# A change to a kernel

A Trainium2 kernel in raw Bass. Each change is traced through the code before it is run; then its result is given, and at the end why.

## The inputs

From the reference program:

~~~python
D_MODEL = 1024
BATCH = 1
SEQ = 512
DEPTH = 2
GRID_W = 64
CTX_LEN = 256
N_MIXERS = 2
BLK = 128
WINDOW = 128
ROPE_BASE = 10000.0
EPS = 1e-6
NEG_INF = -1e30
A_HEADS = 16
A_KV_HEADS = 4
A_GROUP = A_HEADS // A_KV_HEADS
A_HEAD_DIM = 64
A_WIDTH = A_HEADS * A_HEAD_DIM
A_KV_WIDTH = A_KV_HEADS * A_HEAD_DIM
A_IN = A_WIDTH + 2 * A_KV_WIDTH + A_WIDTH
B_HEADS = 16
B_NOPE = 64
B_ROPE = 32
B_V = 64
B_Q_RANK = 256
B_KV_RANK = 128
B_WIDTH = B_HEADS * B_V
B_IN = B_Q_RANK + B_KV_RANK + B_ROPE + B_WIDTH
CHUNK = 64
HEAD_DIM = 64
ROPE_THETA = 10000.0
A_Q_HEADS = (D_MODEL // 2) // HEAD_DIM
A_KV_HEADS_2 = A_Q_HEADS // 4
A_WINDOW = 128
A_PREV_CHUNKS = A_WINDOW // CHUNK
B_KEY_DIM = 128
B_VAL_DIM = 128
B_HEADS_2 = (D_MODEL // 2) // B_VAL_DIM
B_BLOCK = 32
C_HEADS = D_MODEL // HEAD_DIM
C_PREV_CHUNKS = 8
REL_CLIP = 128
D_FF = 2816
CONV_WIDTH = 3
A_Q_DIM = A_Q_HEADS * HEAD_DIM
A_KV_DIM = A_KV_HEADS_2 * HEAD_DIM
B_QK_DIM = B_HEADS_2 * B_KEY_DIM
ODD_IN = 3 * C_DIM
def setup_inputs(seed=0):
    out = dict(first_inputs(seed))
    for name, value in second_inputs(seed + 1).items():
        if name != "x":
            out[name + "_2"] = value
    return out
def setup_inputs(seed=0):
    import zlib
    import numpy as np
    out = dict(_drawn_inputs(seed))
    spreads = {}
    factors = {'norm_g_0': 4.621,
     'a_sinks_0': 8.0,
     'norm_g_1': 7.003,
     'b_q_norm_1': 8.0,
     'b_kv_norm_1': 4.59,
     'even_sinks_2': 8.0,
     'hgrn_norm_w_2': 3.477,
     'ffn_conv_b_2': 3.54}
    for name, (base, spread) in spreads.items():
        noise = np.random.default_rng([zlib.crc32(name.encode()), seed]).standard_normal(out[name].shape)
        drawn = base * np.exp(spread * noise) if base else spread * noise
        out[name] = __import__('jax').numpy.asarray(drawn.astype(out[name].dtype))
    for name, factor in factors.items():
        out[name] = (out[name] * factor).astype(out[name].dtype)
    return out
~~~

## The kernel

This version passes the check below. Parts that the changes do not touch are left out, as marked.

~~~python
from contextlib import ExitStack
import numpy as np
import concourse.bass as bass
from concourse import mybir
F32 = mybir.dt.float32
BF16 = mybir.dt.bfloat16
F32R = mybir.dt.float32r
U8 = mybir.dt.uint8
U32 = mybir.dt.uint32
ALU = mybir.AluOpType
ACT = mybir.ActivationFunctionType
AX_X = mybir.AxisListType.X
P = 128
D = 1024
KC = D // P
S = 512
C = 256
R = S + C
# ... lines 19 to 24 left out
HD = 64
# ... lines 26 to 44 left out
    def mark(self, *key):
        self.n += 1
        self.values[(self.name, key)] = self.n
        return self.sem, 1
# ... lines 49 to 53 left out
def build(nc, d, out, band_dram, values, final):
    ctx = ExitStack()
    with ctx:
        def sb(name, shape, dt=F32):
            return ctx.enter_context(nc.sbuf_tensor(name, shape, dt))
        def signal(name):
            return Signal(ctx.enter_context(nc.semaphore(name)), name, values, final)
        ps = ctx.enter_context(nc.psum_tensor("ps", [P, 8, 512], F32))
        base = {"free": 0}
        overlays = []
        def over(name, offset, floats, dt=F32):
            with nc.sbuf_tensor("pad_" + name, [P, max(offset, 1)], F32) if offset else ExitStack():
                with nc.sbuf_tensor(name, [P, floats], dt) as t:
                    overlays.append(offset + floats)
                    return t
        AR = 12288
        SQR = AR + 18688
        HH = over("HH", 0, KC * R, F32R)[:, :].rearrange("p (k r) -> p k r", r=R)
# ... lines 72 to 78 stand in the diff
        YT = over("YT", NT * D, NT * D)[:, :].rearrange("p (t c) -> p t c", c=D)
        GROW = over("GROW", 2 * NT * D, D)
        ARENA = over("ARENA", AR, 18688)
        SQ0 = over("SQ0", AR, KC * R)[:, :].rearrange("p (k r) -> p k r", r=R)
        SQ = over("SQ", SQR, 2 * R)[:, :].rearrange("p (a b) -> p a b", b=R)
        ACC = over("ACC", SQR + 2 * R, R)[:, :]
# ... lines 85 to 87 left out
        TMP = over("TMP", SQR, 4 * 512)[:, :].rearrange("p (a b) -> p a b", b=512)
        VR = over("VR", SQR, 4 * P)[:, :].rearrange("p (t c) -> p t c", c=P)
        HM = over("HM", SQR + 512, P)
        MROW = over("MROW", SQR + 3 * 512, 256)
        maskf = over("maskf", SQR + 1024, 512)[:, :]
        def arena_r(name, offset, n, width=S):
            return over(name, AR + offset, n * width, F32R)[:, :].rearrange("p (k r) -> p k r", r=width)
        a_oh, a_ol = arena_r("a_oh", 0, 8, R), arena_r("a_ol", 10752, 8, R)
        e_oh = [arena_r("e_oh0", 0, 4), arena_r("e_oh1", 7680, 4)]
# ... lines 97 to 102 stand in the diff
                over("a_q2_1", SQR, 2 * R, F32R)[:, :].rearrange("p (h r) -> p h r", r=R)]
        e_kh = over("e_kh", PK, 2 * S, F32R)[:, :].rearrange("p (j r) -> p j r", r=S)
        e_kl = arena_r("e_kl", 2048, 2)
        e_q2 = [over(f"e_q2_{i}", PK + (2 + 2 * i) * S, 2 * S, F32R)[:, :].rearrange("p (h r) -> p h r", r=S)
                for i in range(2)]
        o_kh, o_kl, o_q2 = [over(f"o_{n}", PK + 2 * i * S, 2 * S, F32R)[:, :].rearrange("p (b r) -> p b r", r=S)
                            for i, n in enumerate(("kh", "kl", "q2"))]
        o_bh, o_bl = arena_r("o_bh", 13312, 2), arena_r("o_bl", 12288, 2)
        f_h, f_l = arena_r("f_h", 0, 10), arena_r("f_l", 5120, 10)
# ... lines 112 to 117 stand in the diff
        WL = sb("WL", [P, SPLIT, SLOT], F32R)
        COL = sb("COL", [P, 4 * P])
        ROPE = sb("ROPE", [P, 2, 512])
# ... lines 121 to 136 left out
        STAT = sb("STAT", [P, 4, 8])
# ... lines 138 to 144 left out
        def part(a, n):
            return ARENA[:, a:a + n]
# ... lines 147 to 159 left out
        landed = [ctx.enter_context(nc.semaphore(f"landed{i}")) for i in range(RAW)]
        vecs_in = ctx.enter_context(nc.semaphore("vecs_in"))
        consts_in = ctx.enter_context(nc.semaphore("consts_in"))
        ada_in = [ctx.enter_context(nc.semaphore(f"ada_in{i}")) for i in range(4)]
        rows_in = ctx.enter_context(nc.semaphore("rows_in"))
        ext_in = ctx.enter_context(nc.semaphore("ext_in"))
        rope_in = [ctx.enter_context(nc.semaphore(f"rope_in{i}")) for i in range(3)]
        band_in = [ctx.enter_context(nc.semaphore(f"band_in{i}")) for i in range(2)]
        grow_in = ctx.enter_context(nc.semaphore("grow_in"))
        heads_in = ctx.enter_context(nc.semaphore("heads_in"))
        stored = ctx.enter_context(nc.semaphore("stored"))
# ... lines 171 to 202 left out
        for hf in range(2):
# ... lines 204 to 248 left out
        def ahead(act, key, more):
            upto = min(split_at[key] + more, len(split_keys) - 1)
            while split_done[0] <= upto:
# ... lines 252 to 255 left out
                nc.scalar.activation(parts_of(k)[0], raw_slot(k), ACT.Copy).then_inc(*split_hi.mark(k))
# ... lines 257 to 261 left out
        def claim(pe, b, *next_readers):
            for sgn, key in readers[b]:
                pe.wait_ge(*sgn[key])
            readers[b] = list(next_readers)
            return ps[:, b, :]
# ... lines 267 to 271 left out
        def t_bank(key):
            b = TB[turn["t"] % len(TB)]
            turn["t"] += 1
            values[("bank", key)] = b
            return b
        def bank(key):
            return ps[:, values.get(("bank", key), 0), :]
# ... lines 279 to 290 left out
        def sum_squares(pool, st, k, rows):
# ... lines 292 to 296 left out
            nc.gpsimd.tensor_tensor(ACC[:, 0:rows], SQ[:, 0, 0:rows] if k == 1 else ACC[:, 0:rows],
                                    SQ[:, k % 2, 0:rows], ALU.add).then_inc(*summed.mark(st, k))
# ... lines 299 to 339 left out
                        ins = nc.tensor.matmul(ps[32 * j:32 * j + 32, values[("bank", ("ss", "n0", a))], 0:n],
                                               ones[:, 0:32], SQ0[:, 4 * g + j, a:a + n], start=(g == 0), stop=(g == 1))
# ... lines 342 to 354 left out
                ins = nc.tensor.matmul(ps[32 * j:32 * j + 32, values[("bank", ("ss", st))], :], ones[:, 0:32],
                                       TMP[:, j, :], start=(g == 0), stop=(g == 1))
# ... lines 357 to 366 left out
        def late_parts_act(act, st, ready, w):
            for k in range(8):
# ... lines 369 to 373 left out
                nc.scalar.activation(TMP[:, k % 4, :], XC[:, k, 0:S], ACT.Square).then_inc(*squared.mark(st, k))
            act.wait_ge(*statted[st, 7])
            nc.scalar.activation(TMP[:, 0, :], bank(("ss", st)), ACT.Copy).then_inc(*act_out.mark("ss", st))
        def late_root_act(act, st, first):
# ... lines 378 to 382 left out
            nc.scalar.activation(R2B, bank(("rinv", st, 0)), ACT.Copy).then_inc(*act_out.mark("r2", st))
# ... lines 384 to 417 left out
            tl = A["jobs"][r]["tiles"][i]
            n = 2 * (A["at"](r, i) % 2)
            return ps[:, n:n + 2, :].rearrange("p a b -> p (a b)")[:, tl["off"]:tl["off"] + tl["n"] * P]
        def att_scores(pe, A, r, i):
# ... lines 422 to 429 left out
            for c0, w, lhs, rhs in job["tiles"][i]["parts"]:
                c0 += job["tiles"][i]["off"]
# ... lines 432 to 436 left out
            ins.then_inc(*scores_made.mark(A["name"], r, i))
        def att_max(dve, A, r, i):
# ... lines 439 to 441 left out
            dve.wait_ge(*scores_made[A["name"], r, i])
# ... lines 443 to 447 left out
            nc.vector.tensor_scalar(nb, MX[:, t % 4:t % 4 + 1], -A["scale"],
                                    NSINK[:, job["sink"]:job["sink"] + 1], ALU.mult, ALU.min)\
                .then_inc(*max_made.mark(A["name"], r, i))
        def att_exp(act, A, r, i):
# ... lines 452 to 454 left out
            if t >= 4:
                q, j = A["seq"][t - 4]
                act.wait_ge(*turned[A["name"], q, j, len(A["jobs"][q]["tiles"][j]["lots"]) - 1])
            nc.scalar.activation(PB[:, t % 4, 0:job["tiles"][i]["n"] * P], score_span(A, r, i), ACT.Exp,
                                 bias=NB[:, r % 4, i:i + 1], scale=A["scale"], accum_out=SUM[:, r % 4, i:i + 1])\
# ... lines 460 to 473 left out
        def att_spread(pe, A, r):
# ... lines 475 to 478 left out
            for i in range(A["jobs"][r]["nq"]):
                for h in (r - 1, r):
                    p0 = HD * (h % 2)
# ... lines 482 to 495 left out
            for g, (first, blks, eng) in enumerate(A["jobs"][r]["tiles"][i]["lots"]):
# ... lines 497 to 503 left out
        def att_keep(eng_name, A, r, i):
            for g, (first, blks, eng) in enumerate(A["jobs"][r]["tiles"][i]["lots"]):
# ... lines 506 to 517 left out
                else:
                    nc.scalar.activation(dst, src, ACT.Copy).then_inc(*pt_act.mark(*key))
        def att_pv(pe, A, r, q0, q1):
# ... lines 521 to 525 left out
                        for g, (first, blks, eng) in enumerate(A["jobs"][h]["tiles"][i]["lots"]):
                            pe.wait_ge(*(pt_dve if eng == "dve" else pt_act)[A["name"], h, i, g])
            for q in range(q0, q1):
                for h in (r - 1, r):
                    blk, a, z, v = A["jobs"][h]["pv"][q]
                    p0 = HD * (h % 2)
# ... lines 532 to 570 left out
        def att_act(act, A):
            for t in range(A["steps"]):
                r, i = att_at(A, t)
                q, j = att_at(A, t - 2)
                if q is not None:
# ... lines 576 to 585 stand in the diff
                    q = A["spread_at"][t]
                    g = A["gate"](A["jobs"][q])
                    pool.wait_ge(*bc_made[A["name"], q])
# ... lines 589 to 593 left out
        def pair_q_high(act, A, m, hh):
            p0, q2 = HD * hh, A["q2"][m % 2]
            if m >= 2:
                n = A["per"] * (m - 1) - 1
                act.wait_ge(*scores_made[A["name"], n, A["jobs"][n]["nq"] - 1])
            nc.scalar.activation(q2[p0:p0 + HD, hh, :], A["q"][p0:p0 + HD, m, :], ACT.Copy)\
                .then_inc(*act_out.mark("q2", A["name"], m, hh))
        def pair_q_low(dve, A, m, hh):
            p0, q2 = HD * hh, A["q2"][m % 2]
# ... lines 603 to 606 left out
        def pair_k_high(act, A, j):
            nc.scalar.activation(A["kh"][:, j, :], A["k"][:, j, :], ACT.Copy).then_inc(*act_out.mark("kh", A["name"], j))
        def pair_k_low(dve, A, j):
            dve.wait_ge(*act_out["kh", A["name"], j])
            nc.vector.tensor_tensor(A["kl"][:, j, :], A["k"][:, j, :], A["kh"][:, j, :].bitcast(F32), ALU.subtract)\
                .then_inc(*dve_out.mark("kl", A["name"], j))
        def pair_prep(A):
# ... lines 614 to 628 left out
            def wait(pe, r, i):
                if i == 0:
                    m = r // A["per"]
                    pe.wait_ge(*dve_out["q2", A["name"], m, r % 2])
                    pe.wait_ge(*dve_out["kl", A["name"], m // 2])
            A.update({"prep_act": act_step_, "prep_dve": dve_step_, "score_wait": wait})
# ... lines 635 to 660 left out
        swap8 = [i ^ 8 for i in range(32)]
# ... lines 662 to 664 left out
        def rope_products(dve, key, src, cos, sin, n, swap, made=act_out):
            kp = src.shape[0]
            dve.wait_ge(*made[("raw",) + key])
            nc.vector.stream_shuffle(TMP[0:kp, 2, 0:n], src, swap).then_inc(*dve_out.mark("swapped", *key))
            nc.vector.tensor_tensor(TMP[0:kp, 3, 0:n], src, cos, ALU.mult).then_inc(*dve_out.mark("cosed", *key))
            dve.wait_ge(*dve_out[("swapped",) + key])
            nc.vector.tensor_tensor(TMP[0:kp, 2, 0:n], TMP[0:kp, 2, 0:n], sin, ALU.mult)\
                .then_inc(*dve_out.mark("sinned", *key))
        def rope_sum(dve, key, dsts, n):
            dve.wait_ge(*dve_out[("sinned",) + key])
            for dst, p0, p1 in dsts:
                ins = nc.vector.tensor_tensor(dst, TMP[p0:p1, 2, 0:n], TMP[p0:p1, 3, 0:n], ALU.add)
            ins.then_inc(*dve_out.mark("roped", *key))
            dve.wait_ge(*dve_out[("roped",) + key])
        raw = [TMP[:, 0, :], TMP[:, 1, :]]
        raw_user = {}
        a_q = part(0, 6144).rearrange("p (m r) -> p m r", r=R)
        a_k = part(6144, 3072).rearrange("p (j r) -> p j r", r=R)
        a_v = part(9216, 1536).rearrange("p (t n) -> p t n", n=256)
        a_g = part(10752, 6144).rearrange("p (m r) -> p m r", r=R)
        b_v = part(0, 6144).rearrange("p (t n) -> p t n", n=1024)
# ... lines 686 to 695 stand in the diff
        e_qb = part(3584, 2048).rearrange("p (m r) -> p m r", r=S)
        e_f = part(5632, 2048).rearrange("p (m r) -> p m r", r=S)
        e_kk = part(7680, 2048).rearrange("p (m r) -> p m r", r=S)
        e_cum = part(9728, 2048).rearrange("p (m r) -> p m r", r=S)
        e_kd = part(11776, 2048).rearrange("p (m r) -> p m r", r=S)
        e_gb = part(13824, 2048).rearrange("p (m r) -> p m r", r=S)
# ... lines 702 to 715 left out
        def tile(n, parts, lots, off=0):
            return {"n": n, "parts": parts, "lots": lots, "off": off}
        def a_jobs():
            jobs = []
            for m in range(8):
                for seg in ("lat", "ctx"):
                    for hh in range(2):
                        p0, kv = HD * hh, m // 2
                        kh, kl = a_kh[:, kv, :], a_kl[:, kv, :]
                        v = lambda blk: a_v[:, blk, kv * HD:(kv + 1) * HD]
                        tiles = []
# ... lines 727 to 749 left out
        def two_parts(dve, hi, lo, src, done):
            chain(dve, dve_step, nc.vector.tensor_copy(hi, src))
            nc.vector.tensor_tensor(lo, src, hi.bitcast(F32), ALU.subtract).then_inc(*o_made.mark(*done))
# ... lines 753 to 755 left out
        def a_keep(dve, job, r):
            m, seg = job["pair"]
            r0, nr = (0, S) if seg == "lat" else (S, C)
# ... lines 759 to 765 left out
        def a_parts_pool(pool, job):
# ... lines 767 to 769 left out
            r0, nr = (0, S) if seg == "lat" else (S, C)
            g = a_gate(job)
            pool.wait_ge(*dve_out["a scaled", m, seg])
            nc.gpsimd.tensor_copy(a_oh[:, m, r0:r0 + nr], g).then_inc(*pool_out.mark("a high", m, seg))
# ... lines 774 to 802 left out
        def a_fill_dve(dve, t):
# ... lines 804 to 816 left out
            if r < len(fillers):
                key = ("ada",) + fillers[r]
                dve.wait_ge(*grouped[key])
                if fillers[r][2] == 0:
                    if r:
                        dve.wait_ge(*grouped["mods", *fillers[r - KC][:2]])
# ... lines 823 to 827 left out
        ATT_A = pair_prep(finish_att({"name": "A", "jobs": a_jobs(), "scale": HD ** -0.5, "keep_o": a_keep, "parts_pool": a_parts_pool,
# ... lines 829 to 834 left out
                                      "q": a_q, "k": a_k, "q2": a_q2, "kh": a_kh, "kl": a_kl}))
        def b_jobs():
            jobs = []
            for m in range(16):
# ... lines 839 to 847 stand in the diff
            return jobs
        def b_gate(job):
            return b_g[:, job["pair"][0], :]
        def b_keep(dve, job, r):
# ... lines 852 to 896 stand in the diff
                            "score_wait": b_wait})
        def e_jobs():
            jobs = []
            for m in range(4):
                for hh in range(2):
                    p0, kv = HD * hh, m // 2
                    v = lambda blk: e_v[:, blk, kv * HD:(kv + 1) * HD]
                    tiles = []
# ... lines 905 to 928 left out
        def o_jobs():
            jobs = []
            for m in range(16):
                p0 = HD * (m % 2)
                tiles = []
# ... lines 934 to 944 left out
        def o_prep_act(act, m, i):
            p0 = HD * (m % 2)
            o0 = HD - p0
            if i == 0:
                if m >= 2:
                    act.wait_ge(*scores_made["O", m - 2, 3])
# ... lines 951 to 956 left out
        def o_prep_dve(dve, m, i):
            p0 = HD * (m % 2)
# ... lines 959 to 974 left out
        ATT_O = finish_att({"name": "O", "jobs": o_jobs(), "scale": 1.0, "keep_o": o_keep, "score_wait": o_wait,
# ... lines 976 to 1003 left out
        def gpsimd_program(pool):
            pool.dma_start(ROPE[:, :, :], d["k_rope_a"]).then_inc(rope_in[0], 16)
# ... lines 1006 to 1022 left out
            pool.wait_ge(*dve_out["roped", "aq", 7])
            pool.dma_start(ROPE[:, :, :], d["k_rope_b"]).then_inc(rope_in[1], 16)
            for m in range(8):
                split_low(pool, split_keys[split_at["a_o", m] + 2])
                sum_squares(pool, "n1", m, R)
            pool.wait_ge(*x_made["ao", 7, "ctx"])
            pool.dma_start(b_ukv, d["b_w_ukv_1"]).then_inc(heads_in, 16)
# ... lines 1030 to 1036 stand in the diff
            split_low(pool, ("e_gb", 3))
            pool.wait_ge(*o_made["E", (3, "lat")])
            for m in range(8):
                split_low(pool, split_keys[split_at["e_o", m] + 2])
# ... lines 1041 to 1048 left out
            for m in range(16):
                if m >= 2:
                    pool.wait_ge(*scores_made["O", m - 2, 3])
# ... lines 1052 to 1057 left out
                nc.gpsimd.tensor_tensor(o_bl[:, m % 2, :], o_band[:, m % 2, :], o_bh[:, m % 2, :].bitcast(F32),
                                        ALU.subtract).then_inc(*pool_out.mark("band low", m))
# ... lines 1060 to 1071 left out
        def split_low(pool, key):
            while low_done[0] <= split_at[key]:
# ... lines 1074 to 1077 left out
                nc.gpsimd.tensor_tensor(lo, raw_slot(k), hi.bitcast(F32), ALU.subtract).then_inc(*split_lo.mark(k))
# ... lines 1079 to 1081 left out
        def tensor_program(pe):
# ... lines 1083 to 1091 left out
            for t in range(6):
                for hf in range(2):
# ... lines 1094 to 1099 left out
                    ins.then_inc(*x_turned.mark(t, hf))
# ... lines 1101 to 1106 left out
                    ins = nc.tensor.matmul(ps[32 * g:32 * g + 32, values[("bank", "ada0")], :], SIL[:, k, :],
                                           ada0(k)[:, 512 * g:512 * (g + 1)], start=(k == 0), stop=(k == 7))
# ... lines 1109 to 1208 left out
        def mixer_a_pe(pe):
# ... lines 1210 to 1218 left out
            pe.wait_ge(*dve_out["roped", "aq", 7])
            pe.wait_ge(*act_out["ag", 7, "ctx"])
# ... lines 1221 to 1224 left out
        def mixer_b_pe(pe):
# ... lines 1226 to 1230 left out
            for m in range(8):
                lin(pe, "bg", ("b_g", m), m, h_at, LAT, lambda m, s: (act_out, ("bg", m)))
                if m == 1:
                    norm_stats(pe, "nkv", 1, 6, 2)
                    norm_stats(pe, "nq", 2, 4, 1)
                if m == 2:
# ... lines 1237 to 1256 stand in the diff
            for m in range(8):
                lin(pe, "bo", ("b_o", m), m, lambda r0, nr: lambda k: b_g[:, k, r0:r0 + nr], LAT,
                    lambda m, s: (x_made, ("bo", m)), split=False,
                    ready=(lambda k: o_made["B", (k, "lat")]) if m == 0 else None)
        def even_pe(pe):
# ... lines 1262 to 1278 left out
            pe.wait_ge(*dve_out["roped", "eq", 3])
# ... lines 1280 to 1321 left out
                        ins = nc.tensor.matmul(ps[:, values[("bank", ("gd", n, q))], t * P:(t + 1) * P], g_ke[rows, t, :],
                                               e_i[rows, t, n * P:(n + 1) * P], start=True, stop=True,
                                               tile_position=(32 * q, 0))
# ... lines 1325 to 1345 left out
        def turn_y(pe, m):
            b = lin_bank(("yt", m))
            claim(pe, b, (dve_out, ("yt", m)))
            pe.wait_ge(*dve_out["part", 1, 2, m])
# ... lines 1350 to 1352 left out
        def ffn_pe(pe, l):
            before, after = ("s02", "s03") if l == 0 else ("s12", "s13")
            for what, i in ffn_order():
# ... lines 1356 to 1369 left out
                if l == 1 and i == 2:
                    for t in range(NT):
                        for hf in range(2):
# ... lines 1373 to 1377 left out
                            ins.then_inc(*x_turned.mark("out", t, hf))
# ... lines 1379 to 1416 left out
        def scalar_program(act):
# ... lines 1418 to 1464 left out
            nc.scalar.activation(mrow0, bank("ada0"), ACT.Copy).then_inc(*act_out.mark("mrow0"))
# ... lines 1466 to 1468 left out
            for m in range(2):
                copy_out(act, raw[m % 2], ("ak", m, "lat"), ("raw", "ak", m))
                act.wait_ge(*grouped["ak", m, "ctx"])
# ... lines 1472 to 1481 left out
            for m in range(8):
                act.wait_ge(*dve_out["roped", "aq", m - 2] if m >= 2 else dve_out["roped", "ak", m])
# ... lines 1484 to 1491 left out
            act.wait_ge(*dve_out["roped", "aq", 7])
# ... lines 1493 to 1497 left out
            for m in range(8):
                act.wait_ge(*x_made["ao", m, "ctx"])
# ... lines 1500 to 1503 left out
            for s, r0, nr in BOTH:
                copy_out(act, b_ckv[:, r0:r0 + nr], ("ckv", 0, s), ("ckv", s))
            ahead(act, ("b_ckv", 0), 3)
            act.wait_ge(*grouped["kr", 0, "lat"])
# ... lines 1508 to 1516 stand in the diff
                ahead(act, ("b_cq", m), 3)
            act.wait_ge(*dve_out["krs"])
            norm_act(act, "nkv", 1, lambda k: b_ckv, lambda k: act_out["cq", 1], R)
            norm_sqrt(act, "nkv", 1, 6)
            norm_act(act, "nq", 2, lambda k: b_cq[:, k, :], lambda k: act_out["cq", k], S)
            act.wait_ge(*diag_made["nkv"])
            norm_sqrt(act, "nq", 2, 4)
            for m in range(8):
# ... lines 1525 to 1534 stand in the diff
            ahead(act, ("e_f", 0), 2)
            late_parts_act(act, "s00", lambda k: x_made["nf", k], 0)
            ahead(act, ("e_f", 0), 4)
# ... lines 1538 to 1554 left out
            for i in range(2):
                ahead(act, ("e_i", i, 0), 2)
                for t in range(4):
                    copy_out(act, e_i[:, t, i * 256:(i + 1) * 256], (f"ei{i}", t), (f"ei{i}", t),
                             scale=STAT[:, 1, t:t + 1])
# ... lines 1560 to 1608 left out
        def hgrn_act_gates(act):
# ... lines 1610 to 1612 left out
            for n in range(4):
                act.wait_ge(*dve_out["lc", n])
                nc.scalar.activation(e_qb[:, n, :], e_cum[:, n, :], ACT.Exp).then_inc(*act_out.mark("ec", n))
                nc.scalar.activation(e_kd[:, n, :], e_cum[:, n, :], ACT.Exp, scale=-1.0).then_inc(*act_out.mark("enc", n))
# ... lines 1617 to 1630 left out
        def ffn_act(act, l):
# ... lines 1632 to 1639 left out
            def high(m):
# ... lines 1641 to 1643 left out
                nc.scalar.activation(f_h[:, m % 10, :], f_e[:, m % 2, :], ACT.Copy).then_inc(*act_out.mark("fh", l, m))
            for what, i in ffn_order():
# ... lines 1646 to 1650 left out
                else:
# ... lines 1652 to 1656 left out
                    for m in range(8):
                        if i == 2:
                            act.wait_ge(*dve_out["part", l, 2, m])
                            norm_square(act, after, m, y_of[after][:, m, :], S)
                        ahead(act, ("down", l, i, m), 2)
        def vector_program(dve):
# ... lines 1663 to 1681 left out
            nc.vector.tensor_tensor(LB[:, 2, :], l1, LB[:, 0, :], ALU.subtract).then_inc(*dve_out.mark("lbd"))
# ... lines 1683 to 1715 left out
            normed_parts(dve, "n1", 1)
            dve.wait_ge(rope_in[1], 16)
            dve.wait_ge(*act_out["kr", "lat"])
# ... lines 1719 to 1727 stand in the diff
                ins = nc.vector.scalar_tensor_tensor(b_ckv[:, a:a + n], b_ckv[:, a:a + n], col("b_kv_norm_1", 0),
                                                     bank(("rinv", "nkv", a // P))[:, 0:n], ALU.mult, ALU.mult)
            ins.then_inc(*dve_out.mark("ckvn"))
            dve.wait_ge(*rinv_made["nkv", 4])
            norm_recip(dve, "nq", 4)
            dve.wait_ge(*rinv_made["nq", 0])
            for k in range(2):
# ... lines 1735 to 1745 stand in the diff
            dve.wait_ge(*rinv_made["nf", 0])
            for k in range(9):
                if k < 8:
# ... lines 1749 to 1799 left out
        def normed_parts(dve, st, l=None, w=None):
            dve.wait_ge(*rinv_made[st, 0 if l is None else 4])
# ... lines 1802 to 1849 left out
        def even_dve(dve):
# ... lines 1851 to 1866 left out
            for n in range(4):
                dve.wait_ge(*act_out["ef", n])
                nc.vector.tensor_scalar(e_f[:, n, :], e_f[:, n, :], LB[:, 5, n:n + 1], LB[:, 4, n:n + 1],
                                        ALU.mult, ALU.add).then_inc(*dve_out.mark("f0", n))
# ... lines 1871 to 1955 left out
        def ffn_dve(dve, l):
            cw, cb = f"conv_w{l}", "ffn_conv_b_2"
            y = y_of["s03" if l == 0 else "s13"]
            def conv(m):
# ... lines 1960 to 1968 left out
                nc.vector.scalar_tensor_tensor(c[:, 2:S], u[:, 0:S - 2], col(cw, m), c[:, 2:S],
                                               ALU.mult, ALU.add).then_inc(*dve_out.mark("conv", l, m))
# ... lines 1971 to 1975 left out
            def low(m):
                dve.wait_ge(*act_out["fh", l, m])
                nc.vector.tensor_tensor(f_l[:, m % 10, :], f_e[:, m % 2, :], f_h[:, m % 10, :].bitcast(F32),
                                        ALU.subtract).then_inc(*dve_out.mark("fa", l, m))
            for what, i in ffn_order():
# ... lines 1981 to 1991 left out
                for m in range(8):
# ... lines 1993 to 1998 left out
                    else:
                        dve.wait_ge(*dve_out["part", l, i - 1, m])
                        ins = nc.vector.tensor_tensor(y[:, m, :], src, y[:, m, :], ALU.add)
                    ins.then_inc(*dve_out.mark("part", l, i, m))
# ... lines 2003 to 2019 left out
def rope_tables():
    def axial(rot_dim):
# ... lines 2022 to 2027 left out
        return np.cos(ang).T, np.sin(ang).T
    ca, sa = axial(64)
    cb, sb_ = axial(32)
    p = np.arange(P)
    s16 = np.where(p % 32 < 16, -1.0, 1.0)[:, None].astype(np.float32)
    s8 = np.where(np.arange(32) % 16 < 8, -1.0, 1.0)[:, None].astype(np.float32)
# ... lines 2034 to 2042 stand in the diff
    e = np.stack([np.cos(ang)[at], np.sin(ang)[at] * s16], 1).astype(np.float32)
    return a.astype(np.float32), b, e.astype(np.float32)
def constants():
    a, b, e = rope_tables()
    rot = np.zeros((P, 2, P), np.float32)
    r = np.arange(P)
# ... lines 2049 to 2066 left out
def lay_out(inputs):
    a = {n: np.ascontiguousarray(v) for n, v in inputs.items()}
    for n in ("c", "c_ctx", "norm_g_0", "ada_b_0", "norm_g_1", "ada_b_1", "b_q_norm_1", "b_kv_norm_1",
              "final_g", "norm_w_2", "hgrn_lb_logits_2", "hgrn_norm_w_2", "ffn_conv_b_2"):
        a[n] = a[n].reshape(-1, P)
    cols = np.arange(a["even_w_in_2"].shape[2])
# ... lines 2073 to 2078 stand in the diff
    a.update(constants())
    return a
def program(nc, arrays, values, final):
# ... lines 2082 to 2095 left out
~~~

## The check

Each version is built for the chip and then run in the instruction-level simulator with its race detector on. The run must end, and the outputs must be finite and agree with the reference within bounds. A version can fail by a data race, a semaphore race, a deadlock, NaN or inf, wrong values, a read of memory that it has not written, or a refusal by the build. The simulator fills memory that was never written with NaN and refuses most reads of bytes that still belong to an earlier tile.

## Change 1, to the kernel above

~~~diff
--- before.py
+++ after.py
@@ -72,7 +72,6 @@
         HL = over("HL", KC * R, KC * R, F32R)[:, :].rearrange("p (k r) -> p k r", r=R)
         PB = over("PB", 0, 4 * R)[:, :].rearrange("p (t n) -> p t n", n=R)
         PT0, PT1 = [over(f"PT{i}", 4 * R + i * 6 * S, 6 * S)[:, :].rearrange("p (b q) -> p b q", q=S) for i in range(2)]
-        BQ = over("BQ", KC * R + 6 * S, 4 * S)[:, :].rearrange("p (b r) -> p b r", r=S)
         GB = over("GB", 0, 5120)
         ADA = over("ADA", 0, 6 * 2 * D)
         OUTB = over("OUTB", 0, NT * D)
@@ -97,6 +96,9 @@
         e_ol = [arena_r("e_ol0", 9728, 4), arena_r("e_ol1", 11776, 4)]
         o_oh, o_ol = arena_r("o_oh", 0, 8), arena_r("o_ol", 4096, 8)
         PK = KC * R + 6 * S
+        b_qh, b_ql = [over(n, PK + 2 * i * S, 2 * S, F32R)[:, :].rearrange("p (b r) -> p b r", r=S)
+                      for i, n in enumerate(("b_qh", "b_ql"))]
+        b_rh, b_rl = [over(n, PK + (4 + i) * S, S, F32R)[:, :] for i, n in enumerate(("b_rh", "b_rl"))]
         a_kh = over("a_kh", PK, 4 * R, F32R)[:, :].rearrange("p (j r) -> p j r", r=R)
         a_kl = arena_r("a_kl", 6144, 4, R)
         a_q2 = [arena_r("a_q2_0", 16896, 2, R),
@@ -112,6 +114,9 @@
         ctx.enter_context(nc.sbuf_tensor("regions", [P, max(overlays)], F32))
         XC = sb("XC", [P, KC, R])
         raww = sb("raww", [P, RAW, SLOT])
+        with nc.sbuf_tensor("b_kk", [P, 4 * R], F32R) as t:
+            b_kk = t[:, :].rearrange("p (b r) -> p b r", r=R)
+            b_kh, b_kl = b_kk[:, 0:2, :], b_kk[:, 2:4, :]
         WH = sb("WH", [P, SPLIT, SLOT], F32R)
         with nc.sbuf_tensor("PT2", [P, 6 * S], F32) as t:
             PT = [PT0, PT1, t[:, :].rearrange("p (b q) -> p b q", q=S)]
@@ -576,10 +581,10 @@
                     att_keep("act", A, q, j)
                 if r is not None:
                     att_exp(act, A, r, i)
+                if r is not None and "prep_act" in A and r + 1 < len(A["jobs"]):
+                    A["prep_act"](act, r + 1, i)
                 if t in A["spread_at"]:
                     att_spread_keep(act, A, A["spread_at"][t])
-                if r is not None and "prep_act" in A and r + 1 < len(A["jobs"]):
-                    A["prep_act"](act, r + 1, i)
         def att_pool(pool, A):
             for t in range(A["steps"]):
                 if t in A["spread_at"]:
@@ -686,10 +691,10 @@
         b_g = part(6144, 4096).rearrange("p (m r) -> p m r", r=S)
         b_cq = part(10240, 1024).rearrange("p (m r) -> p m r", r=S)
         b_ckv = part(11264, 768)
-        b_k = part(12032, 1536).rearrange("p (b r) -> p b r", r=R)
+        b_kr = b_kraw = part(12032, 768)
+        b_qraw = part(12800, 512)
         b_ukv = part(13568, 2048)
         b_uq = part(15616, 3072).rearrange("p (k n) -> p k n", n=1536)
-        b_raw, b_q = BQ[:, 0:2, :], BQ[:, 2:4, :]
         e_q = part(0, 2048).rearrange("p (m r) -> p m r", r=S)
         e_k = part(2048, 1024).rearrange("p (m r) -> p m r", r=S)
         e_v = part(3072, 512).rearrange("p (t n) -> p t n", n=P)
@@ -839,9 +844,10 @@
                 p0 = HD * (m % 2)
                 tiles = []
                 for i in range(NT):
-                    q = b_q[0:96, m % 2, i * P:(i + 1) * P]
-                    k = b_k[0:96, m % 2, :]
-                    tiles.append(tile(6, [(0, 512, q, k[:, 0:512]), (512, 256, q, k[:, 512:768])],
+                    qh, ql = (b[0:96, m % 2, i * P:(i + 1) * P] for b in (b_qh, b_ql))
+                    kh, kl = (b[0:96, m % 2, :] for b in (b_kh, b_kl))
+                    tiles.append(tile(6, [(a, w, q, k[:, a:a + w]) for a, w in ((0, S), (S, C))
+                                          for q, k in ((qh, kh), (ql, kh), (qh, kl))],
                                       [(0, [0, 1, 2], "dve"), (3, [3, 4, 5], "act")]))
                 pv = [(b, 0, S, b_v[:, b, m * HD:(m + 1) * HD]) for b in range(6)]
                 jobs.append({"nq": NT, "tiles": tiles, "pv": pv, "sink": None, "p0": p0, "pair": (m // 2, "lat")})
@@ -852,45 +858,122 @@
             g = b_gate(job)
             dve.wait_ge(*gated["B", r])
             nc.vector.tensor_tensor(g, ps[:, 7, :], g, ALU.mult).then_inc(*o_made.mark("B", job["pair"]))
-        def b_prep_pe(pe, m, i):
+        def b_keys_up(pe, p, n):
+            a, w = ((0, S), (S, C))[n]
+            b = t_bank(("bk", p, n))
+            claim(pe, b, (act_out, ("kraw", p, n)))
+            nc.tensor.matmul(ps[:, b, 0:w], b_ukv[:, p * P:(p + 1) * P], b_ckv[:, a:a + w],
+                             start=True, stop=True).then_inc(*grouped.mark("bk", p, n))
+        def b_queries_up(pe, p):
+            b = t_bank(("bq", p))
+            claim(pe, b, (act_out, ("qraw", p)))
+            for k in range(2):
+                ins = nc.tensor.matmul(ps[:, b, :], b_uq[:, k, p * P:(p + 1) * P], b_cq[:, k, :],
+                                       start=(k == 0), stop=(k == 1))
+            ins.then_inc(*grouped.mark("bq", p))
+        def b_rope_up(pe, g):
+            b = t_bank(("br", g))
+            claim(pe, b, (act_out, ("raw", "br", g)))
+            for k in range(2):
+                ins = nc.tensor.matmul(ps[:, b, :], b_uq[:, k, 1024 + g * P:1024 + (g + 1) * P], b_cq[:, k, :],
+                                       start=(k == 0), stop=(k == 1))
+            ins.then_inc(*grouped.mark("br", g))
+        def b_keys_raw(act, p, n):
+            a, w = ((0, S), (S, C))[n]
+            act.wait_ge(*grouped["bk", p, n])
+            if p:
+                act.wait_ge(*dve_out["bkl", 2 * p - 1])
+            nc.scalar.activation(b_kraw[:, a:a + w], bank(("bk", p, n))[:, 0:w], ACT.Copy).then_inc(*act_out.mark("kraw", p, n))
+        def b_queries_raw(act, p):
+            act.wait_ge(*grouped["bq", p])
+            if p:
+                act.wait_ge(*dve_out["bql", 2 * p - 1])
+            nc.scalar.activation(b_qraw, bank(("bq", p)), ACT.Copy, scale=96 ** -0.5).then_inc(*act_out.mark("qraw", p))
+        def b_rope_raw(act, g):
+            act.wait_ge(*grouped["br", g])
+            if g:
+                act.wait_ge(*dve_out["brl", g - 1])
+            nc.scalar.activation(raw[1], bank(("br", g)), ACT.Copy, scale=96 ** -0.5)\
+                .then_inc(*act_out.mark("raw", "br", g))
+        def b_rope_high(act, g):
+            act.wait_ge(*dve_out["roped", "br", g])
+            nc.scalar.activation(b_rh, raw[1], ACT.Copy).then_inc(*act_out.mark("brh", g))
+        def b_rope_low(dve, g):
+            dve.wait_ge(*act_out["brh", g])
+            nc.vector.tensor_tensor(b_rl, raw[1], b_rh.bitcast(F32), ALU.subtract).then_inc(*dve_out.mark("brl", g))
+        def b_keys_high(act, h):
+            p0 = HD * (h % 2)
+            act.wait_ge(*act_out["kraw", h // 2, 1])
+            if h >= 2:
+                act.wait_ge(*scores_made["B", h - 2, 3])
+            nc.scalar.activation(b_kh[0:HD, h % 2, :], b_kraw[p0:p0 + HD, :], ACT.Copy).then_inc(*act_out.mark("bkh", h))
+        def b_queries_high(act, h):
+            p0, r0 = HD * (h % 2), 32 * (h % 4)
+            act.wait_ge(*act_out["qraw", h // 2])
+            nc.scalar.activation(b_qh[0:HD, h % 2, :], b_qraw[p0:p0 + HD, :], ACT.Copy).then_inc(*act_out.mark("bqh", h))
+            act.wait_ge(*act_out["brh", h // 4])
+            nc.scalar.activation(b_qh[HD:96, h % 2, :], b_rh[r0:r0 + 32, :].bitcast(F32), ACT.Copy)\
+                .then_inc(*act_out.mark("bqr", h))
+        def b_keys_low(dve, h):
+            p0 = HD * (h % 2)
+            dve.wait_ge(*act_out["bkh", h])
+            nc.vector.tensor_tensor(b_kl[0:HD, h % 2, :], b_kraw[p0:p0 + HD, :], b_kh[0:HD, h % 2, :].bitcast(F32),
+                                    ALU.subtract).then_inc(*dve_out.mark("bkl", h))
+        def b_queries_low(dve, h):
+            p0, r0 = HD * (h % 2), 32 * (h % 4)
+            dve.wait_ge(*act_out["bqh", h])
+            nc.vector.tensor_tensor(b_ql[0:HD, h % 2, :], b_qraw[p0:p0 + HD, :], b_qh[0:HD, h % 2, :].bitcast(F32),
+                                    ALU.subtract).then_inc(*dve_out.mark("bql", h))
+            dve.wait_ge(*dve_out["brl", h // 4])
+            nc.vector.tensor_copy(b_ql[HD:96, h % 2, :], b_rl[r0:r0 + 32, :].bitcast(F32))\
+                .then_inc(*dve_out.mark("bqrl", h))
+        def b_prep_pe(pe, n, i):
+            h = n - 1
+            p, g = h // 2 + 1, h // 4 + 1
+            if h % 2 == 0 and h < 14:
+                if i == 2:
+                    b_keys_up(pe, p, 0)
+                if i == 3:
+                    b_keys_up(pe, p, 1)
+            if h % 2 and h < 15 and i == 0:
+                b_queries_up(pe, p)
+            if h % 4 == 1 and h < 13 and i == 1:
+                b_rope_up(pe, g)
+        def b_prep_act(act, n, i):
+            h = n - 1
+            p, g = h // 2 + 1, h // 4 + 1
+            if h % 2 and h < 15 and i == 0:
+                b_queries_raw(act, p)
             if i == 0:
-                b = t_bank(("bq", m))
-                claim(pe, b, (act_out, ("raw", "bq", m)))
-                for k in range(2):
-                    ins = nc.tensor.matmul(ps[0:96, b, :], b_uq[:, k, m * 96:(m + 1) * 96], b_cq[:, k, :],
-                                           start=(k == 0), stop=(k == 1))
-                ins.then_inc(*grouped.mark("bq", m))
-            elif i < 3:
-                a, n = ((0, S), (S, C))[i - 1]
-                b = t_bank(("bk", m, a))
-                claim(pe, b, (act_out, ("bk", m, a)))
-                nc.tensor.matmul(ps[0:HD, b, 0:n], b_ukv[:, m * P:m * P + HD], b_ckv[:, a:a + n],
-                                 start=True, stop=True).then_inc(*grouped.mark("bk", m, a))
-        def b_prep_act(act, m, i):
-            if i == 0:
-                act.wait_ge(*grouped["bq", m])
-                if m >= 2:
-                    act.wait_ge(*dve_out["roped", "bq", m - 2])
-                nc.scalar.activation(b_raw[0:96, m % 2, :], bank(("bq", m))[0:96, :], ACT.Copy, scale=96 ** -0.5)\
-                    .then_inc(*act_out.mark("raw", "bq", m))
-            elif i < 3:
-                a, n = ((0, S), (S, C))[i - 1]
-                act.wait_ge(*grouped["bk", m, a])
-                if m >= 2:
-                    act.wait_ge(*scores_made["B", m - 2, 3])
-                nc.scalar.activation(b_k[0:HD, m % 2, a:a + n], bank(("bk", m, a))[0:HD, 0:n], ACT.Copy)\
-                    .then_inc(*act_out.mark("bk", m, a))
-        def b_prep_dve(dve, m, i):
+                b_keys_high(act, n)
             if i == 1:
-                rope_products(dve, ("bq", m), b_raw[0:96, m % 2, :], ROPE[0:96, 0, :], ROPE[0:96, 1, :], S, swap8)
-            elif i == 2:
-                if m >= 2:
-                    dve.wait_ge(*scores_made["B", m - 2, 3])
-                rope_sum(dve, ("bq", m), [(b_q[0:96, m % 2, :], 0, 96)], S)
+                b_queries_high(act, n)
+            if h % 2 == 0 and h < 14:
+                if i == 2:
+                    b_keys_raw(act, p, 0)
+                if i == 3:
+                    b_keys_raw(act, p, 1)
+            if h % 4 == 1 and h < 13 and i == 1:
+                b_rope_raw(act, g)
+            if h % 4 == 2 and h < 14 and i == 2:
+                b_rope_high(act, g)
+        def b_prep_dve(dve, n, i):
+            h = n - 1
+            g = h // 4 + 1
+            if i == 1:
+                b_keys_low(dve, n)
+            if i == 2:
+                b_queries_low(dve, n)
+            if h % 4 == 1 and h < 13 and i == 3:
+                rope_products(dve, ("br", g), raw[1], ROPE[:, 0, :], ROPE[:, 1, :], S, swap8)
+            if h % 4 == 2 and h < 14 and i == 0:
+                rope_sum(dve, ("br", g), [(raw[1], 0, P)], S)
+            if h % 4 == 2 and h < 14 and i == 3:
+                b_rope_low(dve, g)
         def b_wait(pe, r, i):
             if i == 0:
-                pe.wait_ge(*act_out["bk", r, S])
-                pe.wait_ge(*dve_out["roped", "bq", r])
+                pe.wait_ge(*act_out["bqr", r])
+                pe.wait_ge(*dve_out["bqrl", r])
         ATT_B = finish_att({"name": "B", "jobs": b_jobs(), "scale": 1.0, "keep_o": b_keep, "gate": b_gate,
                             "bc": BC, "bc_free": lambda r: gated["B", r],
                             "prep_pe": b_prep_pe, "prep_act": b_prep_act, "prep_dve": b_prep_dve,
@@ -1030,7 +1113,7 @@
             pool.dma_start(b_uq, d["b_w_uq_1"].rearrange("(k p) n -> p k n", p=P)).then_inc(heads_in, 16)
             split_low(pool, ("b_g", 7))
             att_pool(pool, ATT_B)
-            pool.wait_ge(*dve_out["roped", "bq", 15])
+            pool.wait_ge(*dve_out["roped", "br", 3])
             pool.dma_start(ROPE[:, :, :], d["k_rope_e"]).then_inc(rope_in[2], 16)
             for m in range(8):
                 sum_squares(pool, "nf", m, S)
@@ -1237,20 +1320,22 @@
                     norm_spread(pe, "nkv", 6, (dve_out, ("ckvn",)))
                 if m == 3:
                     norm_spread(pe, "nq", 4, (dve_out, ("cqn", 1)))
-            wkv = b_ukv.rearrange("p (h n) -> p h n", n=P)
             pe.wait_ge(heads_in, 32)
             pe.wait_ge(*dve_out["ckvn"])
+            pe.wait_ge(*dve_out["cqn", 1])
+            b_rope_up(pe, 0)
+            b_keys_up(pe, 0, 0)
+            b_keys_up(pe, 0, 1)
             for t in range(6):
                 for hf in range(2):
                     b = lin_bank(("bv", t, hf))
                     claim(pe, b, (act_out if hf else dve_out, ("bv", t, hf)))
-                    nc.tensor.matmul(ps[:, b, :], b_ckv[:, t * P:(t + 1) * P], wkv[:, hf * 8:hf * 8 + 8, HD:P],
+                    nc.tensor.matmul(ps[:, b, :], b_ckv[:, t * P:(t + 1) * P], b_ukv[:, 1024 + hf * 512:1024 + (hf + 1) * 512],
                                      start=True, stop=True).then_inc(*grouped.mark("bv", t, hf))
-            pe.wait_ge(*dve_out["cqn", 1])
-            for i in range(4):
-                b_prep_pe(pe, 0, i)
-            pe.wait_ge(*dve_out["krs"])
-            pe.wait_ge(*act_out["kr", "ctx"])
+                if t == 0:
+                    b_queries_up(pe, 0)
+            pe.wait_ge(*act_out["krh"])
+            pe.wait_ge(*dve_out["krl"])
             pe.wait_ge(*act_out["bv", 5, 1])
             pe.wait_ge(*dve_out["bv", 5, 0])
             att_pe(pe, ATT_B)
@@ -1508,9 +1593,8 @@
             nc.scalar.activation(raw[0][96:P, :], bank(("kr", 0, "lat"))[96:P, :], ACT.Copy)\
                 .then_inc(*act_out.mark("kr", "lat"))
             act.wait_ge(*grouped["kr", 0, "ctx"])
-            for j in range(2):
-                ins = nc.scalar.activation(b_k[64:96, j, S:R], bank(("kr", 0, "ctx"))[96:P, 0:C], ACT.Copy)
-            ins.then_inc(*act_out.mark("kr", "ctx"))
+            nc.scalar.activation(b_kr[64:96, S:R], bank(("kr", 0, "ctx"))[96:P, 0:C], ACT.Copy)\
+                .then_inc(*act_out.mark("kr", "ctx"))
             ahead(act, ("b_kr", 0), 3)
             for m in range(2):
                 copy_out(act, b_cq[:, m, :], ("cq", m, "lat"), ("cq", m))
@@ -1525,10 +1609,25 @@
                 copy_out(act, b_g[:, m, :], ("bg", m, "lat"), ("bg", m), ACT.Silu)
                 if m < 7:
                     ahead(act, ("b_g", m), min(3, 7 - m))
+            act.wait_ge(*dve_out["krs"])
+            act.wait_ge(*act_out["kr", "ctx"])
+            for i in range(2):
+                ins = nc.scalar.activation(b_kh[HD:96, i, :], b_kr[HD:96, :], ACT.Copy)
+            ins.then_inc(*act_out.mark("krh"))
+            b_rope_raw(act, 0)
+            act.wait_ge(*dve_out["krl"])
+            b_keys_raw(act, 0, 0)
+            b_keys_raw(act, 0, 1)
             for t in range(6):
                 copy_out(act, b_v[:, t, 512:1024], ("bv", t, 1), ("bv", t, 1))
-            for i in range(4):
-                b_prep_act(act, 0, i)
+                if t == 0:
+                    b_queries_raw(act, 0)
+                if t == 1:
+                    b_rope_high(act, 0)
+                if t == 3:
+                    b_keys_high(act, 0)
+                if t == 4:
+                    b_queries_high(act, 0)
             att_act(act, ATT_B)
             norm_act(act, "nf", 8, lambda k: XC[:, k, 0:S], lambda k: x_made["bo", k], S)
             norm_sqrt(act, "nf", 8, 4)
@@ -1719,9 +1818,8 @@
             chain(dve, dve_step, nc.vector.stream_shuffle(TMP[96:P, 2, :], raw[0][96:P, :], swap8))
             nc.vector.tensor_tensor(TMP[96:P, 2, :], TMP[96:P, 2, :], ROPE[96:P, 1, :], ALU.mult)
             chain(dve, dve_step, nc.vector.tensor_tensor(TMP[96:P, 3, :], raw[0][96:P, :], ROPE[96:P, 0, :], ALU.mult))
-            for j in range(2):
-                ins = nc.vector.tensor_tensor(b_k[64:96, j, 0:S], TMP[96:P, 2, :], TMP[96:P, 3, :], ALU.add)
-            ins.then_inc(*dve_out.mark("krs"))
+            nc.vector.tensor_tensor(b_kr[64:96, 0:S], TMP[96:P, 2, :], TMP[96:P, 3, :], ALU.add)\
+                .then_inc(*dve_out.mark("krs"))
             norm_recip(dve, "nkv", 6)
             for a, n in ((0, S), (S, C)):
                 dve.wait_ge(*rinv_made["nkv", a // P])
@@ -1735,11 +1833,21 @@
                 nc.vector.scalar_tensor_tensor(b_cq[:, k, :], b_cq[:, k, :], col("b_q_norm_1", k),
                                                bank(("rinv", "nq", 0)), ALU.mult, ALU.mult)\
                     .then_inc(*dve_out.mark("cqn", k))
+            dve.wait_ge(*act_out["krh"])
+            for i in range(2):
+                ins = nc.vector.tensor_tensor(b_kl[HD:96, i, :], b_kr[HD:96, :], b_kh[HD:96, i, :].bitcast(F32),
+                                              ALU.subtract)
+            ins.then_inc(*dve_out.mark("krl"))
+            rope_products(dve, ("br", 0), raw[1], ROPE[:, 0, :], ROPE[:, 1, :], S, swap8)
+            rope_sum(dve, ("br", 0), [(raw[1], 0, P)], S)
             for t in range(6):
                 dve.wait_ge(*grouped["bv", t, 0])
                 nc.vector.tensor_copy(b_v[:, t, 0:512], bank(("bv", t, 0))).then_inc(*dve_out.mark("bv", t, 0))
-            for i in range(4):
-                b_prep_dve(dve, 0, i)
+                if t == 3:
+                    b_rope_low(dve, 0)
+                if t == 4:
+                    b_keys_low(dve, 0)
+            b_queries_low(dve, 0)
             att_dve(dve, ATT_B)
             residual(dve, "bo", LAT, 1)
             norm_recip(dve, "nf", 4)
@@ -2034,9 +2142,7 @@
     a = np.stack([np.tile(ca, (2, 1)), np.tile(sa, (2, 1)) * s16], 1)
     sb_ = sb_ * s8
     b = np.zeros((P, 2, S), np.float32)
-    b[0:64, 0] = 1.0
-    b[64:96, 0], b[64:96, 1] = cb, sb_
-    b[96:128, 0], b[96:128, 1] = cb, sb_
+    b[:, 0], b[:, 1] = np.tile(cb, (4, 1)), np.tile(sb_, (4, 1))
     inv = np.float32(10000.0) ** (-np.arange(0, 64, 2, dtype=np.float32) / np.float32(64))
     ang = (np.arange(S, dtype=np.float32)[:, None] * inv[None, :]).T
     at = E_ORDER[p % 64] % 32
@@ -2073,6 +2179,9 @@
     for head in range(10):
         cols[64 * head:64 * head + 64] = 64 * head + E_ORDER
     a["even_w_in_2"] = np.ascontiguousarray(a["even_w_in_2"][:, :, cols])
+    for n, k in (("b_w_uq_1", 96), ("b_w_ukv_1", P)):
+        w = a[n].reshape(-1, 16, k)
+        a[n] = np.concatenate([w[:, :, 0:64].reshape(len(w), -1), w[:, :, 64:k].reshape(len(w), -1)], 1)
     w = a.pop("ffn_conv_w_2")
     a["conv_w0"], a["conv_w1"] = w[0].reshape(-1, P), w[1].reshape(-1, P)
     a["odd_rel_bias_rev"] = np.ascontiguousarray(a.pop("odd_rel_bias_2")[0][:, ::-1])
~~~

### Trace

1. Hunks in order.
- `BQ` goes.
- `b_qh`, `b_ql`, `b_rh`, `b_rl` (F32R) appear at `PK`.
- `b_kk` (3072 F32R) is laid under `WH`.
- `att_act` runs `prep_act` before `att_spread_keep`.
- `b_k` becomes `b_kr = b_kraw` (12032, 768 floats), and `b_qraw` sits at 12800 (512 floats).
- `b_jobs` takes three products per span.
- The B prep helpers are rewritten: banks "bk", "bq", "br"; marks kraw, qraw, brh, brl, bkh, bqh, bqr, bkl, bql, bqrl.
- Pool waits on `"roped", "br", 3`.
- `mixer_b_pe`, `scalar_program` and `vector_program` get new prologues.
- `rope_tables` tiles table b four times, and `lay_out` groups the columns of both up-projections.

2. Space at `PK`. `KC * R + 6 * S` = 6144 + 3072 = 9216. `b_qh` is 9216–10240, `b_ql` 10240–11264, `b_rh` 11264–11776, `b_rl` 11776–12288, which is `AR`. `PT1` ends at 6144 + 3072 = 9216. In the arena `b_kraw` is 12032–12800, `b_qraw` 12800–13312, and `b_ukv` starts at 13568. No overlap.

3. Do the first writes to `b_kk` meet live weights in `WH`? The writer is `nc.scalar.activation(b_kh[HD:96, i, :], b_kr[HD:96, :], ACT.Copy)`, after the eight "bg" copies. The copy for m=7 follows the group for `("bg", 7)`, so PE has read the last slot. `ahead(act, ("b_g", m), min(3, 7 - m))` stops at slot 7, and the "bo" product is `split=False`. The next printed split is `ahead(act, ("e_f", 0), 2)`, after `att_act`, whose last exp follows the last scores. The SLOT size is left out. `HL` under `b_rh` is likewise finished with by then.

4. `b_kr` and `b_kraw` share bytes. Are the rope keys saved first? Scalar waits `dve_out["krs"]` and `act_out["kr", "ctx"]`, copies rows 64–96 into both `b_kh` slots, and marks krh. Vector waits krh, writes `b_kl[HD:96]` from `b_kr[HD:96]` and `b_kh[HD:96]` (both start at 64), and marks krl. Scalar waits krl before `b_keys_raw(act, 0, 0)`. Saved in time.

5. Trips of the steady loop.
- n=1 (h=0): i=0 scalar `b_keys_high(1)`, p0=64; i=1 `b_queries_high(1)`; vector i=1 `b_keys_low(1)`, i=2 `b_queries_low(1)`; i=2 and 3 scalar `b_keys_raw(1, ·)`, waiting `dve_out["bkl", 1]`, which vector marks at i=1.
- n=2 (h=1): i=0 `b_queries_raw(1)` waits `"bql", 1`, marked one head earlier; i=1 `b_rope_raw(1)` waits `"brl", 0` from the prologue; vector i=3 runs `rope_products`.
- n=3 (h=2): vector i=0 `rope_sum`; scalar i=2 `b_rope_high(1)`, after its own `bqr` read for head 3 at i=1; vector i=3 `b_rope_low(1)`, after `b_queries_low(3)` at i=2.
- n=15 (h=14): only keys and queries high and low; h < 14 stops the rest.
No printed wait points at something later on its own queue.

6. Can PE overtake the splits or a writer overtake PE? For head n the `b_kh` write waits `scores_made["B", h - 2, 3]`, the `b_qh` write follows on scalar, and the vector low writes wait for bkh and bqh. `b_wait` takes `bqr` and `bqrl`, each the last mark of its engine for that head, on counters that only rise, so bkh, bkl and bql are covered. The krh and krl rows are waited for once before `att_pe`.

7. Prologue on PE: `b_rope_up(0)`, keys 0 and 1, bv t=0, then queries. Scalar drains rope, then keys, then bv (0,1), then queries. Vector reaches its bv copies only after `rope_products` on `("raw", "br", 0)`, which scalar marks before waiting for krl; vector has marked krl before that. No cycle. `t_bank` choices depend on `TB`, which is left out.

8. Tables and columns. Rope groups hold four heads of 32 rows, and `b_rh[r0:r0 + 32]` with r0 = 32·(h%4) picks head h. Query columns 0–1023 are nope and 1024–1535 rope; key columns 0–1023 are nope and values follow at 1024, as the matmuls index. The table tiled by 4 gives all groups the same cos and sin, and rows 96–128 keep their old values for kr.

9. Operand legality of the new vector instructions. `b_keys_low(dve, h)` sets `p0 = HD * (h % 2)` and issues `tensor_tensor(b_kl[0:HD, ...], b_kraw[p0:p0 + HD, :], b_kh[0:HD, ...].bitcast(F32), ALU.subtract)`. For h=0 both inputs start at partition 0. For h=1 the first starts at 64 and the second at 0, both in SBUF (`b_kraw` is an arena part, `b_kh` lies under `WH`). Does that matter? The Trainium skill's VectorE page says the compiler back end compares the start partitions of a `tensor_tensor`'s SBUF inputs and refuses the instruction with NCC_IBIR297 when they differ. It also names that pair as one that can hang with a later Vector instruction.

10. Could something remove the mismatch? A different start for the output would be harmless, but here the two inputs differ. `b_queries_low` repeats it: `b_qraw[p0:p0 + HD, :]` at 64 against `b_qh[0:HD, ...]` at 0, for every odd h. Eight heads times two instructions carry the fault. By contrast `pair_q_high` writes `q2[p0:p0 + HD, hh, :]`, keeping p0 on both sides, and the kr rope uses `ROPE[96:P]` against `raw[0][96:P]`. The scalar copies and the `b_rl` vector copy have one input each, so they may move partitions.

11. Step 5 covers the scalar reorder too: prep comes earlier than the spread copy, and the waits seen in it belong to products made before that point. The placement of `prep_pe` within `att_pe` is left out, so a cycle there cannot be excluded.

12. Weighing. Buffers, waits and column layout hold where printed. The odd-head subtractions are illegal on every schedule, and the fault is met while the kernel is built, before any run. The forecast is a refusal by the build over inputs at partitions 64 and 0. The residual doubt is whether this build applies that comparison; a pass or a late deadlock is the remainder.

Verdict before the run: the build refuses it (chance of passing: 14 in 100).

### Result

The version failed with a data race.

~~~text
RaceCondition: Single-core race (core 0)
WRITE(b_rh) without proper synchronization with prior op READ(b_rh) which is Activation instruction #482, but this WRITE is only synchronized with Activation instructions through #479.
Prior Instruction I-14219 : ACT Activation wait:S[act_out]>=111 out=[dt.float32r@b_qh_set+66048:[[1024, 32], [1, 512]]] in=[dt.float32@b_rh_set+49152:[[512, 32], [1, 512]], 0, 1, 0] func=ActivationFunctionType.Copy  update:S[act_out]++1
Current Instruction I-14229 : ACT Activation wait:S[dve_out]>=172 out=[dt.float32r@b_rh_set:[[512, 128], [1, 512]]] in=[dt.float32@TMP_set+512:[[2048, 128], [1, 512]], 0, 1, 0] func=ActivationFunctionType.Copy  update:S[act_out]++1
~~~

## Trying a fix

The message names two Scalar instructions. #482, I-14219, reads `b_rh_set+49152`, which is 96·512, so partition 96. It writes `b_qh_set+66048`, which is 64·1024 + 512, slot 1. This is the `bqr` copy of head 3. I-14229 overwrites all of `b_rh`: `b_rope_high(act, 1)`, run at n=3, i=2, one trip after that read. Its only wait is `dve_out["roped", "br", 1]` (172), and the write is synchronized with Activation only through #479. Queue order, on which step 5 leaned, does not complete the read. The change set this off by keeping one `b_rh` for all groups. `b_rope_low` has the same slip: it overwrites `b_rl` behind the `bqrl` copy of head 3, on Vector. A repair can make each write wait for its group's last reader, head 4g − 1, on its own engine's counter.

~~~diff
--- before.py
+++ after.py
@@ -898,7 +898,11 @@
         def b_rope_high(act, g):
             act.wait_ge(*dve_out["roped", "br", g])
+            if g:
+                act.wait_ge(*act_out["bqr", 4 * g - 1])
             nc.scalar.activation(b_rh, raw[1], ACT.Copy).then_inc(*act_out.mark("brh", g))
         def b_rope_low(dve, g):
             dve.wait_ge(*act_out["brh", g])
+            if g:
+                dve.wait_ge(*dve_out["bqrl", 4 * g - 1])
             nc.vector.tensor_tensor(b_rl, raw[1], b_rh.bitcast(F32), ALU.subtract).then_inc(*dve_out.mark("brl", g))
         def b_keys_high(act, h):
~~~

For g = 1, 2, 3 the awaited marks belong to heads 3, 7 and 11, each issued one trip earlier on the same engine, so neither wait can close a cycle. No buffer or count changes. `b_kraw`, `b_qraw` and `raw[1]` already have waits that reach both engines' readers. What remains is a fault that the early stop hid: a bank cycle around the left-out `att_pe`, a later overlay race, or wrong values. The printed code shows none, so a pass is likely. Chance of passing: 80 in 100.

The patched version passed the check.

The pass confirms that nothing else in the check fails once both waits stand; the patched version was not run on a chip. The `act_out["bqr", 4 * g - 1]` wait cures the reported race. The `b_rl` wait closes the same gap in the printed lines, but no run tested it alone: the body of `att_dve` and part of `att_max` are left out, and a wait there may already have covered the copy, so "the same slip" is not shown by a run. The cause says "its group's last reader, head 4g − 1"; that head belongs to group g − 1.

## Why change 1 failed

The deciding rule is the checker's, as its message shows for Scalar: on a scalar or vector queue, position alone does not count an earlier read as complete when a later instruction overwrites what it read. Before the change Scalar only wrote `b_raw`, behind `dve_out["roped", "bq", m - 2]`.

Harm on a chip looks unlikely (not run): the Trainium skill's PSUM page calls ScalarE's queue strict FIFO, its ScalarE page gives a back-to-back overlap of about 93 ns, and `att_exp` is issued between read and write.

The trace in hindsight. Step 5 went wrong. It wrote "scalar i=2 `b_rope_high(1)`, after its own `bqr` read for head 3 at i=1" and "vector i=3 `b_rope_low(1)`, after `b_queries_low(3)` at i=2", then tested only for deadlock. Queue order was taken as completion. The new code itself waits on its own engine elsewhere: `act.wait_ge(*act_out["brh", h // 4])` and `dve.wait_ge(*dve_out["brl", h // 4])`. The reverse edge, before the single `b_rh` or `b_rl` is rewritten, had no printed wait that reached the last copy out of it. Step 12's "waits and column layout hold where printed" repeats this.

Steps 9, 10 and 12 named unequal input partitions as a build refusal. The operands were read correctly, and the VectorE page does report NCC_IBIR297 for them. Yet the failing version reached the simulator, and the patched version passes with the subtractions of `b_keys_low` and `b_queries_low` unchanged, so this check does not apply that comparison. Whether the pair could hang a chip stays open (not run).

To carry over. When a single buffer is reused per group of heads, find the last reader of the old contents on each engine and require that a wait or an explicit drain before the rewrite covers it, a wait being on its own mark or on one ordered after its completion, even when reader and writer share one scalar or vector queue.
